# A change to a kernel

A Trainium2 kernel in Tile for eight cores. Each change is traced through the code before it is run; then its result is given, and at the end why.

## The inputs

From the reference program:

~~~python
D_MODEL = 1024
BATCH = 1
SEQ = 1024
DEPTH = 1
GRID_W = 64
N_HEADS = 8
HEAD_DIM = 64
ATTN_WIDTH = N_HEADS * HEAD_DIM
CONV_WIDTH = D_MODEL // 2
CONV_K = 3
WIN_ROWS_MAX = 8
WIN_COLS = 16
Q_COL_BLOCK = 16
KEY_COL_SPAN = 32
D_FF = 4 * D_MODEL
EPS = 1e-6
NEG_INF = -1e30
PROJ_SPLITS = [ATTN_WIDTH, ATTN_WIDTH, ATTN_WIDTH, CONV_WIDTH, CONV_WIDTH, CONV_WIDTH, D_MODEL]
PROJ_WIDTH = 3 * ATTN_WIDTH + 3 * CONV_WIDTH + 2 * D_MODEL
kernel_name = "hybrid_natten2d_shortconv_gated_encoder"
_drawn_inputs = setup_float32
def setup_float32(seed: int = 0) -> dict:
    key = jax.random.key(0)
    ks = jax.random.split(key, 16)
    f32 = jnp.float32
    def nrm(k, shape, scale):
        return jax.random.normal(k, shape, f32) * scale
    return {
        "x": nrm(ks[0], (BATCH, SEQ, D_MODEL), 1.0),
        "norm1_g": 1.0 + nrm(ks[1], (DEPTH, D_MODEL), 0.02),
        "w_in": nrm(ks[2], (DEPTH, D_MODEL, PROJ_WIDTH), D_MODEL ** -0.5),
        "q_norm_g": 1.0 + nrm(ks[3], (DEPTH, HEAD_DIM), 0.02),
        "k_norm_g": 1.0 + nrm(ks[4], (DEPTH, HEAD_DIM), 0.02),
        "rpb": nrm(ks[5], (DEPTH, N_HEADS, 2 * WIN_ROWS_MAX - 1, 2 * WIN_COLS - 1), 0.5),
        "conv_w": nrm(ks[6], (DEPTH, CONV_K, CONV_WIDTH), CONV_K ** -0.5),
        "w_attn_branch": nrm(ks[7], (DEPTH, ATTN_WIDTH, D_MODEL), ATTN_WIDTH ** -0.5),
        "w_conv_branch": nrm(ks[8], (DEPTH, CONV_WIDTH, D_MODEL), CONV_WIDTH ** -0.5),
        "w_o": nrm(ks[9], (DEPTH, D_MODEL, D_MODEL), D_MODEL ** -0.5),
        "norm2_g": 1.0 + nrm(ks[10], (DEPTH, D_MODEL), 0.02),
        "w_mlp_in": nrm(ks[11], (DEPTH, D_MODEL, D_FF), D_MODEL ** -0.5),
        "w_mlp_out": nrm(ks[12], (DEPTH, D_FF, D_MODEL), D_FF ** -0.5),
    }
def setup_float32(seed=0):
    import zlib
    import numpy as np
    out = dict(_drawn_inputs(seed))
    spreads = {}
    factors = {'norm1_g': 2.842, 'q_norm_g': 22.906, 'k_norm_g': 28.354, 'norm2_g': 12.19, 'rpb': 34.065}
    for name, (base, spread) in spreads.items():
        noise = np.random.default_rng([zlib.crc32(name.encode()), seed]).standard_normal(out[name].shape)
        drawn = base * np.exp(spread * noise) if base else spread * noise
        out[name] = __import__('jax').numpy.asarray(drawn.astype(out[name].dtype))
    for name, factor in factors.items():
        out[name] = (out[name] * factor).astype(out[name].dtype)
    return out
def setup_inputs():
    return {k: jnp.asarray(v).astype(jnp.bfloat16) for k, v in setup_float32(0).items()}
~~~

## The kernel

This version passes the check below.

~~~python
import contextlib
from concourse import bass, mybir
from concourse.libnrt import (
    PhysicalAddress,
    get_dma_mask_from_physical,
    logical_to_physical_core_id,
)
BF = mybir.dt.bfloat16
F32 = mybir.dt.float32
ALU = mybir.AluOpType
ACT = mybir.ActivationFunctionType
AX = mybir.AxisListType
PSUM = bass.MemoryType.PSUM
DRAM = bass.MemoryType.DRAM
GROUP = [list(range(8))]
ARMS = 256
EPS = 1e-6
NEG = -1e30
def input_shard_spec():
    eight = ("core_a", "core_b", "hbm")
    return {
        "x": (None, eight, None),
        "rpb": (None, eight, None, None),
        "conv_w": (None, None, eight),
        "w_mlp_in": (None, None, "hbm"),
        "w_mlp_out": (None, "hbm", None),
    }
def phys(arm, rank):
    lg = arm.logical - arm.logical % 8 + rank
    return logical_to_physical_core_id(lg, arm.node_id_4, trn_type="TRN2")
def bits(mask):
    return [e for e in range(16) if mask >> e & 1]
def kernel(tc, ins, outs):
    nc = tc.nc
    with contextlib.ExitStack() as es:
        build(tc, nc, ins, outs, es)
def build(tc, nc, ins, outs, es):
    x = ins["x"][0]
    w_in = ins["w_in"][0]
    out = outs[0][0]
    w_mi = ins["w_mlp_in"][0]
    w_mo = ins["w_mlp_out"][0]
    cst = es.enter_context(tc.tile_pool(name="cst", bufs=1))
    wts = es.enter_context(tc.tile_pool(name="wts", bufs=1))
    act = es.enter_context(tc.tile_pool(name="act", bufs=1))
    wrk = es.enter_context(tc.tile_pool(name="wrk", bufs=2))
    sml = es.enter_context(tc.tile_pool(name="sml", bufs=4))
    dram = es.enter_context(tc.tile_pool(name="scr", bufs=1, space=DRAM))
    ps = es.enter_context(tc.tile_pool(name="ps", bufs=8, space=PSUM))
    E = mybir.EngineType
    man = contextlib.ExitStack()
    man.enter_context(tc.manual_schedule(engines={E.PE, E.Activation, E.DVE, E.Pool, E.SP}))
    xall = act.tile([128, 2, 8, 512], BF, name="xall")
    msall3 = act.tile([128, 8, 2], F32, name="msall")
    msall = msall3[:, :, 0]
    rs = msall3[:, :, 1]
    oown = act.tile([128, 8, 64], BF, name="oown")
    yown = act.tile([128, 4, 128], BF, name="yown")
    npeer = act.tile([128, 8, 128], BF, name="npeer")
    prec = act.tile([128, 1024], BF, name="prec")
    chunks = ((0, 512), (512, 768), (768, 1024))
    gaths = []
    for i, (c0, c1) in enumerate(chunks):
        gath = act.tile([128, 8, c1 - c0], BF, name=f"gath{i}")
        gaths.append(gath)
    xo = cst.tile([128, 1024], BF, name="xo")
    nc.sync.dma_start(xo[:, 0:512], x[:, 0:512])
    nc.scalar.dma_start(xo[:, 512:1024], x[:, 512:1024])
    pr1 = cst.tile([8, 128], BF, name="pr1")
    prm = cst.tile([24, 128], BF, name="prm")
    prq = cst.tile([2, 128], BF, name="prq")
    rp = cst.tile([15, 128], BF, name="rp")
    warm = cst.tile([128, 512], BF, name="warm")
    nc.vector.memset(warm[:], 0.0)
    nc.vector.memset(rp[:], 0.0)
    nc.vector.memset(prq[:], 0.0)
    nc.vector.memset(prm[:], 0.0)
    warm1 = cst.tile([128, 1], BF, name="warm1")
    nc.vector.memset(warm1[:], 1.0)
    onesb = cst.tile([128, 128], BF, name="onesb")
    nc.vector.memset(onesb[:], 1.0)
    onesf = cst.tile([64, 128], F32, name="onesf")
    nc.vector.memset(onesf[:], 1.0)
    mhalf = cst.tile([128, 8], F32, name="mhalf")
    nc.vector.memset(mhalf[:], -0.5)
    tiny = cst.tile([128, 1], F32, name="tiny")
    nc.vector.memset(tiny[:], 0.0)
    pid_sp = nc.sync.partition_id()
    pid_act = nc.scalar.partition_id()
    wqkv = wts.tile([128, 8, 192], BF, name="wqkv")
    wcv = wts.tile([128, 8, 192], BF, name="wcv")
    src = w_in[:, 0:3072].rearrange("(k p) (s n) -> p k s n", p=128, s=6)
    for k in range(8):
        eng = nc.scalar if k % 2 == 0 else nc.sync
        pid = pid_act if k % 2 == 0 else pid_sp
        eng.dma_start(
            wqkv[:, k, :].rearrange("p (s j) -> p s j", s=3),
            src[:, k, 0:3, bass.ds(pid * 64, 64)],
        )
    dummy = cst.tile([128, 1], F32, name="dummy")
    nc.scalar.activation(dummy[:], tiny[:], ACT.Exp)
    nc.gpsimd.dma_start(pr1[:], ins["norm1_g"][0].rearrange("(k p) -> k p", p=128))
    nc.gpsimd.dma_start(prq[0:1, 0:64], ins["q_norm_g"][0:1])
    nc.gpsimd.dma_start(prq[1:2, 0:64], ins["k_norm_g"][0:1])
    idf = cst.tile([128, 128], F32, name="idf")
    nc.gpsimd.memset(idf[:], 0.0)
    nc.gpsimd.affine_select(out=idf[:], in_=idf[:], compare_op=ALU.not_equal, fill=1.0, base=0, pattern=[[-1, 128]], channel_multiplier=1)
    idb = cst.tile([128, 128], BF, name="idb")
    nc.vector.tensor_copy(idb[:], idf[:])
    nc.gpsimd.dma_start(rp[:, 48:79], ins["rpb"][0, 0])
    cc = es.enter_context(
        tc.collective(
            replica_groups=GROUP,
            shared_outs=[xall[:], msall3[:], oown[:], yown[:], npeer[:], prec[:]] + [g[:] for g in gaths],
            sems=10,
        )
    )
    wscr = dram.tile([15, 128], BF, name="wscr")
    nc.gpsimd.dma_start(wscr[:], rp[:])
    pw = ps.tile([128, 512], F32, name="ps")
    def keep_warm(n):
        for _ in range(n):
            nc.tensor.matmul(pw[:], warm[:, 0:128], warm[:], start=True, stop=True)
    keep_warm(6)
    pp0 = ps.tile([128, 8], BF, name="ps")
    nc.tensor.transpose(pp0[:], pr1[:], idb[0:8, 0:8])
    g1 = cst.tile([128, 8], F32, name="g1")
    nc.vector.tensor_copy(g1[:], pp0[:])
    xoT = act.tile([128, 8, 128], BF, name="xoT")
    pus = []
    for h in range(2):
        pu = ps.tile([128, 4, 128], BF, name="ps")
        for k in range(4):
            nc.tensor.transpose(pu[:, k, :], xo[:, (h * 4 + k) * 128 : (h * 4 + k + 1) * 128], idb[:])
        pus.append(pu)
    junk = cst.tile([128, 512], BF, name="junk")
    junk2 = cst.tile([128, 512], BF, name="junk2")
    ssa = cst.tile([128, 1], F32, name="ssa")
    ssb = cst.tile([128, 1], F32, name="ssb")
    msb = cst.tile([128, 1], F32, name="msb")
    mro = cst.tile([128, 2], F32, name="mro")
    rso = mro[:, 1:2]
    for h in range(2):
        nc.vector.tensor_copy(xoT[:, 4 * h : 4 * h + 4, :], pus[h][:])
    nc.scalar.activation(junk[:], xo[:, 512:1024], ACT.Square, accum_out=ssa[:])
    nc.vector.tensor_tensor_reduce(junk2[:], xo[:, 0:512], xo[:, 0:512], 1.0, 0.0, ALU.mult, ALU.add, ssb[:])
    nc.vector.tensor_scalar(msb[:], ssb[:], 1.0 / 1024, EPS, ALU.mult, ALU.add)
    def gather_half(h):
        inc = cc.remote_dma_broadcast_einops(
            xall[:, h], xoT[:, h * 4 : h * 4 + 4, :].rearrange("p k n -> p (k n)"), remote_sem=cc.sems[7 + h], repeat="R p f -> S p R f"
        )
        cc.wait_inc(cc.sems[7 + h], inc, acquire=[xall[:, h]])
    gather_half(0)
    flip = cst.tile([64, 128], BF, name="flip")
    nc.gpsimd.memset(flip[:], 0.0)
    nc.gpsimd.affine_select(out=flip[:].rearrange("p (a b) -> p a b", a=2), in_=flip[:].rearrange("p (a b) -> p a b", a=2), compare_op=ALU.not_equal, fill=1.0, base=-63, pattern=[[0, 2], [1, 64]], channel_multiplier=1)
    for k in range(5):
        nc.vector.tensor_scalar(wqkv[:, k, :], wqkv[:, k, :], g1[:, k : k + 1], None, ALU.mult)
    nc.vector.tensor_scalar(mro[:, 0:1], ssa[:], 1.0 / 1024, msb[:], ALU.mult, ALU.add)
    nc.gpsimd.tensor_tensor(rso, mro[:, 0:1], mhalf[:, 0:1], ALU.pow)
    inc = cc.remote_dma_broadcast_einops(msall3[:], mro[:], remote_sem=cc.sems[9], repeat="R p f -> S p R f")
    cc.wait_inc(cc.sems[9], inc, acquire=[msall3[:]])
    gather_half(1)
    msk = cst.tile([128, 64], F32, name="msk")
    mskb = cst.tile([128, 64], BF, name="mskb")
    sent = nc.gpsimd.memset(msk[:], 0.0).ins
    toep = cst.tile([64, 15, 64], BF, name="toep")
    wap = wscr[:]
    nc.gpsimd.dma_start(toep[:], bass.AP(wap.tensor, wap.offset, [[1, 64], [128, 15], [1, 64]]))
    for h in (0, 64):
        nc.gpsimd.affine_select(out=msk[h : h + 64, 0:48], in_=msk[h : h + 64, 0:48], compare_op=ALU.is_ge, fill=NEG, base=8, pattern=[[1, 48]], channel_multiplier=-1)
        nc.gpsimd.affine_select(out=msk[h : h + 64, 16:64], in_=msk[h : h + 64, 16:64], compare_op=ALU.is_ge, fill=NEG, base=7 - 16, pattern=[[-1, 48]], channel_multiplier=1)
    nc.gpsimd.dma_start(prm[18:21, 0:64], ins["conv_w"][0])
    nc.gpsimd.dma_start(prm[8:16, :], ins["norm2_g"][0].rearrange("(k p) -> k p", p=128))
    loads = []
    def wload(dst, srcap, after=None):
        ins_ = nc.sync.dma_start(dst, srcap).ins
        dep = after if after is not None else (loads[-3] if len(loads) >= 3 else None)
        if dep is not None:
            tc.add_manual_dep(ins_, dep.name, mybir.DependencyInfo(mybir.DependencyClass.Sync, mybir.DependencyReason.DATA))
        loads.append(ins_)
    for k in range(8):
        wload(
            wcv[:, k, :].rearrange("p (s j) -> p s j", s=3),
            src[:, k, 3:6, bass.ds(pid_sp * 64, 64)],
            after=sent,
        )
    wgt = wts.tile([128, 8, 2048], BF, name="wgt")
    gsrc = w_in[:, 3072:5120].rearrange("(k p) n -> p k n", p=128)
    wa = wts.tile([128, 4, 1024], BF, name="wa")
    wc = wts.tile([128, 4, 1024], BF, name="wc")
    wo = wts.tile([128, 8, 1024], BF, name="wo")
    wmi = wts.tile([128, 8, 2048], BF, name="wmi")
    for c in (0, 2, 1, 3):
        for h in range(2):
            f = c * 512 + h * 256
            wload(wgt[:, :, f : f + 256], gsrc[:, :, f : f + 256])
    for dst, nm in ((wc, "w_conv_branch"), (wa, "w_attn_branch")):
        bsrc = ins[nm][0].rearrange("(k p) n -> p k n", p=128)
        for h in range(2):
            wload(dst[:, 2 * h : 2 * h + 2, :], bsrc[:, 2 * h : 2 * h + 2, :])
    osrc = ins["w_o"][0].rearrange("(k p) n -> p k n", p=128)
    for h in range(4):
        wload(wo[:, 2 * h : 2 * h + 2, :], osrc[:, 2 * h : 2 * h + 2, :])
    misrc = w_mi.rearrange("(k p) n -> p k n", p=128)
    for h in range(8):
        wload(wmi[:, :, h * 256 : h * 256 + 256], misrc[:, :, h * 256 : h * 256 + 256])
    diag = cst.tile([128, 128], BF, name="diag")
    nc.vector.tensor_scalar(diag[:], idb[:], rso, None, ALU.mult)
    pq0 = ps.tile([128, 2], BF, name="ps")
    nc.tensor.transpose(pq0[:], prq[:], idb[0:2, 0:2])
    keep_warm(12)
    prb = ps.tile([128, 512], F32, name="ps")
    nc.tensor.matmul(prb[:, 0:128], onesb[:], diag[:], start=True, stop=True)
    rb = cst.tile([128, 128], F32, name="rb")
    nc.scalar.copy(rb[:], prb[:, 0:128])
    keep_warm(4)
    uT = act.tile([128, 8, 128], BF, name="uT")
    for k in range(8):
        nc.vector.scalar_tensor_tensor(uT[:, k, :], xoT[:, k, :], g1[:, k : k + 1], rb[:], ALU.mult, ALU.mult)
    pg = cst.tile([128, 24], F32, name="pg")
    g2 = pg[:, 8:16]
    cwf = pg[0:64, 18:21]
    gqk = cst.tile([64, 1], F32, name="gqk")
    grow = cst.tile([128, 64], F32, name="grow")
    gg = cst.tile([128, 2], F32, name="gg")
    nc.vector.tensor_copy(gg[:], pq0[:])
    nc.vector.scalar_tensor_tensor(gqk[:], gg[0:64, 0:1], 8.0, gg[0:64, 1:2], ALU.mult, ALU.mult)
    dg = cst.tile([64, 64], F32, name="dg")
    nc.vector.tensor_scalar(dg[:], idf[0:64, 0:64], gqk[:], None, ALU.mult)
    for k in range(5, 8):
        nc.vector.tensor_scalar(wqkv[:, k, :], wqkv[:, k, :], g1[:, k : k + 1], None, ALU.mult)
    def qk_gain():
        pq1 = ps.tile([128, 512], F32, name="ps")
        nc.tensor.matmul(pq1[:, 0:64], onesf[:], dg[:], start=True, stop=True)
        nc.scalar.copy(grow[:], pq1[:, 0:64])
    def small_vectors():
        pq0 = ps.tile([128, 24], BF, name="ps")
        nc.tensor.transpose(pq0[:], prm[:], idb[0:24, 0:24])
        nc.vector.tensor_copy(pg[:], pq0[:])
    rs2 = cst.tile([128, 8], F32, name="rs2")
    nc.vector.reciprocal(rs2[:], msall)
    em = cst.tile([128, 8], F32, name="em")
    nc.vector.tensor_scalar(em[:], msall, 64 * EPS, None, ALU.mult)
    btab = cst.tile([128, 16, 64], BF, name="btab")
    bint = cst.tile([128, 9, 64], BF, name="bint")
    def bias_table():
        nc.vector.tensor_copy(mskb[:], msk[:])
        nc.vector.memset(bint[0:64, 8, :], NEG)
        nc.vector.memset(bint[64:128, 0, :], NEG)
        for d0, dn in ((0, 8), (8, 7)):
            pt = ps.tile([128, 8, 64], F32, name="ps")
            nc.tensor.matmul(pt[:, 0:dn, :], flip[:], toep[:, d0 : d0 + dn, :], start=True, stop=False)
            nc.tensor.matmul(pt[:, 0:dn, :], idb[:], mskb[:].unsqueeze(1).to_broadcast([128, dn, 64]), start=False, stop=True)
            for h in (0, 1):
                sl = slice(64 * h, 64 * h + 64)
                nc.scalar.copy(btab[sl, d0 + h : d0 + h + dn, :], pt[sl, 0:dn, :])
    def bias_inner():
        nc.gpsimd.tensor_copy(bint[0:64, 0:8, :], btab[0:64, 3:11, :])
        nc.gpsimd.tensor_copy(bint[64:128, 1:9, :], btab[64:128, 4:12, :])
    vt = act.tile([128, 8, 64], BF, name="vt")
    qT = act.tile([64, 1024], BF, name="qT")
    kT = act.tile([64, 1024], BF, name="kT")
    zT = act.tile([64, 1026], BF, name="zT")
    cT = act.tile([64, 1024], BF, name="cT")
    nc.vector.memset(zT[:, 0:1], 0.0)
    nc.vector.memset(zT[:, 1025:1026], 0.0)
    hold = {}
    def xs(t, k):
        return xall[:, k // 4, t, (k % 4) * 128 : (k % 4 + 1) * 128]
    def qkv(t2, h):
        if h == 0:
            hold["j", t2] = ps.tile([128, 2, 256], F32, name="ps")
        pj = hold["j", t2]
        for i in range(2):
            for k in range(4 * h, 4 * h + 4):
                nc.tensor.matmul(pj[:, i, 0:192], xs(2 * t2 + i, k), wqkv[:, k, :], start=i == 0 and k == 0, stop=i == 1 and k == 7)
    def qkv_e(t2):
        pj = hold["j", t2]
        sq = wrk.tile([128, 2, 128], F32, name="sq")
        nc.scalar.activation(sq[:], pj[:, :, 0:128], ACT.Square)
        s2 = sml.tile([128, 4], F32, name="s2")
        nc.vector.tensor_reduce(s2[:], sq[:].rearrange("p i (a b) -> p (i a) b", a=2), axis=AX.X, op=ALU.add)
        m2 = sml.tile([128, 2, 2], F32, name="m2")
        nc.vector.tensor_tensor(
            m2[:],
            s2[:].rearrange("p (i a) -> p i a", a=2),
            em[:, 2 * t2 : 2 * t2 + 2].unsqueeze(2).to_broadcast([128, 2, 2]),
            ALU.add,
        )
        r2 = sml.tile([128, 4], F32, name="r2")
        nc.gpsimd.tensor_tensor(r2[:], m2[:].rearrange("p i a -> p (i a)"), mhalf[:, 0:4], ALU.pow)
        for i in range(2):
            t = 2 * t2 + i
            nc.scalar.mul(vt[:, t, :], pj[:, i, 128:192], rs[:, t : t + 1])
        hold["r", t2] = r2
    def qkv_e2(t2):
        pj = hold["j", t2]
        r2 = hold["r", t2]
        qk = wrk.tile([128, 2, 128], BF, name="qk", bufs=4)
        nc.vector.tensor_tensor(
            qk[:, :, 0:64],
            pj[:, :, 0:64],
            r2[:].rearrange("p (i a) -> p i a", a=2)[:, :, 0:1].to_broadcast([128, 2, 64]),
            ALU.mult,
        )
        for i in range(2):
            nc.vector.scalar_tensor_tensor(qk[:, i, 64:128], pj[:, i, 64:128], r2[:, 2 * i + 1 : 2 * i + 2], grow[:], ALU.mult, ALU.mult)
        hold["k", t2] = qk
    def qkv_t(t2):
        qk = hold["k", t2]
        ts = slice(t2 * 256, t2 * 256 + 256)
        pq = ps.tile([128, 2, 128], BF, name="ps")
        for i in range(2):
            nc.tensor.transpose(pq[:, i, :], qk[:, i, :], idb[:])
        nc.vector.tensor_copy(qT[:, ts], pq[0:64].rearrange("p a b -> p (a b)"))
        nc.vector.tensor_copy(kT[:, ts], pq[64:128].rearrange("p a b -> p (a b)"))
    def cv(t):
        pj = ps.tile([128, 512], F32, name="ps")
        for k in range(8):
            nc.tensor.matmul(pj[:, 0:192], xs(t, k), wcv[:, k, :], start=k == 0, stop=k == 7)
        hold["p", t] = pj
    def cv_e(t):
        pj = hold["p", t]
        cm = wrk.tile([128, 64], F32, name="cm", bufs=4)
        nc.scalar.mul(cm[:], pj[:, 64:128], rs2[:, t : t + 1])
        cz = wrk.tile([128, 128], BF, name="cz", bufs=4)
        nc.scalar.mul(cz[:, 0:64], pj[:, 0:64], rs[:, t : t + 1])
        hold["c", t] = cz, cm
    def cv_z(t):
        pj = hold["p", t]
        cz, cm = hold["c", t]
        nc.vector.tensor_tensor(cz[:, 64:128], pj[:, 128:192], cm[:], ALU.mult)
    def cv_t(t):
        cz, _ = hold["c", t]
        pz = ps.tile([128, 128], BF, name="ps")
        nc.tensor.transpose(pz[:], cz[:], idb[:])
        nc.scalar.copy(cT[:, t * 128 : (t + 1) * 128], pz[0:64, :])
        nc.scalar.copy(zT[:, 1 + t * 128 : 129 + t * 128], pz[64:128, :])
    osend = act.tile([128, 8, 64], BF, name="osend")
    att = {}
    def geom(p):
        r = 2 * p
        return r, 4 <= r <= 10, min(max(r - 4, 0), 8)
    def att_s(p):
        r, inner, s = geom(p)
        n = 576 if inner else 512
        q = qT[:, p * 128 : (p + 1) * 128]
        sb = wrk.tile([128, 576], F32, name="sb")
        pa = ps.tile([128, 512], F32, name="ps")
        nc.tensor.matmul(pa[:], q, kT[:, s * 64 : s * 64 + 512], start=True, stop=True)
        mx = sml.tile([128, 1], F32, name="mx")
        if inner:
            pb = ps.tile([128, 512], F32, name="ps")
            nc.tensor.matmul(pb[:, 0:64], q, kT[:, s * 64 + 512 : s * 64 + 576], start=True, stop=True)
            bias = bint[:].rearrange("p a b -> p (a b)")
            m0 = sml.tile([128, 1], F32, name="m0")
            nc.vector.tensor_tensor_reduce(sb[:, 0:512], pa[:], bias[:, 0:512], -1.0, 3.0e38, ALU.add, ALU.min, m0[:])
            nc.vector.tensor_tensor_reduce(sb[:, 512:576], pb[:, 0:64], bias[:, 512:576], -1.0, m0[:], ALU.add, ALU.min, mx[:])
        else:
            d0 = s - r + 7
            bias = btab[:, d0 : d0 + 8, :].rearrange("p a b -> p (a b)")
            nc.vector.tensor_tensor_reduce(sb[:, 0:512], pa[:], bias, -1.0, 3.0e38, ALU.add, ALU.min, mx[:])
        att[p] = sb, mx, n
    def att_e(p):
        sb, mx, n = att[p]
        pe = wrk.tile([128, 576], BF, name="pe")
        ls = sml.tile([128, 1], F32, name="ls")
        nc.scalar.activation(pe[:, 0:n], sb[:, 0:n], ACT.Exp, bias=mx[:], scale=-1.0, accum_out=ls[:])
        att[p] = (pe, ls)
    def att_t(p):
        r, inner, s = geom(p)
        pe, ls = att[p]
        pt = ps.tile([128, 5, 128], BF, name="ps")
        pT = wrk.tile([128, 5, 128], BF, name="pT")
        for b in range(4):
            nc.tensor.transpose(pt[:, b, :], pe[:, b * 128 : (b + 1) * 128], idb[:])
        if inner:
            nc.tensor.transpose(pt[0:64, 4, :], pe[:, 512:576], idb[:])
        nc.vector.tensor_copy(pT[:, 0:4, :], pt[:, 0:4, :])
        if inner:
            nc.vector.tensor_copy(pT[0:64, 4, :], pt[0:64, 4, :])
        rl = sml.tile([128, 1], F32, name="rl")
        nc.vector.reciprocal(rl[:], ls[:])
        att[p] = (pT, rl)
    def att_o(p):
        r, inner, s = geom(p)
        pT, rl = att[p]
        po = ps.tile([128, 512], F32, name="ps")
        for b in range(4):
            nc.tensor.matmul(po[:, 0:64], pT[:, b, :], vt[:, s // 2 + b, :], start=b == 0, stop=b == 3 and not inner)
        if inner:
            nc.tensor.matmul(po[:, 0:64], pT[0:64, 4, :], vt[0:64, s // 2 + 4, :], start=False, stop=True)
        nc.scalar.mul(osend[:, p, :], po[:, 0:64], rl[:])
    gt = act.tile([128, 16, 128], BF, name="gt")
    gps = {}
    def gate(i):
        grp = (0, 2, 1, 3)[i // 4]
        j = i % 4
        if j == 0:
            gps[0] = ps.tile([128, 4, 128], F32, name="ps")
        pg_ = gps[0]
        c = (grp * 4 + j) * 128
        for k in range(8):
            nc.tensor.matmul(pg_[:, j, :], wgt[:, k, c : c + 128], uT[:, k, :], start=k == 0, stop=k == 7)
        if j == 3:
            nc.scalar.activation(gt[:, grp * 4 : grp * 4 + 4, :], pg_[:], ACT.Tanh, scale=0.5)
    ysend = act.tile([64, 8, 128], BF, name="ysend")
    yf = ysend[:].rearrange("p a b -> p (a b)")
    def conv_steps(h):
        o, e = h * 512, h * 512 + 512
        ca = wrk.tile([64, 512], F32, name="ca")
        cb = wrk.tile([64, 512], F32, name="cb")
        return [
            lambda: nc.vector.tensor_scalar(ca[:], zT[:, o:e], cwf[:, 0:1], None, ALU.mult),
            lambda: nc.vector.scalar_tensor_tensor(cb[:], zT[:, o + 1 : e + 1], cwf[:, 1:2], ca[:], ALU.mult, ALU.add),
            lambda: nc.vector.scalar_tensor_tensor(ca[:], zT[:, o + 2 : e + 2], cwf[:, 2:3], cb[:], ALU.mult, ALU.add),
            lambda: nc.vector.tensor_tensor(yf[:, o:e], ca[:], cT[:, o:e], ALU.mult),
        ]
    def conv_pool(h):
        o, e = h * 512, h * 512 + 512
        ca = wrk.tile([64, 512], F32, name="ca")
        cb = wrk.tile([64, 512], F32, name="cb")
        cd = wrk.tile([64, 512], F32, name="cd", bufs=1)
        nc.gpsimd.tensor_scalar(ca[:], zT[:, o:e], cwf[:, 0:1], None, ALU.mult)
        nc.gpsimd.tensor_scalar(cb[:], zT[:, o + 1 : e + 1], cwf[:, 1:2], None, ALU.mult)
        nc.gpsimd.tensor_scalar(cd[:], zT[:, o + 2 : e + 2], cwf[:, 2:3], None, ALU.mult)
        nc.gpsimd.tensor_tensor(ca[:], ca[:], cb[:], ALU.add)
        nc.gpsimd.tensor_tensor(cb[:], ca[:], cd[:], ALU.add)
        nc.gpsimd.tensor_tensor(yf[:, o:e], cb[:], cT[:, o:e], ALU.mult)
    def wcv_scale(ks, on_act):
        for k in ks:
            if on_act:
                nc.scalar.mul(wcv[:, k, :], wcv[:, k, :], g1[:, k : k + 1])
            else:
                nc.vector.tensor_scalar(wcv[:, k, :], wcv[:, k, :], g1[:, k : k + 1], None, ALU.mult)
    for t2 in range(4):
        qkv(t2, 0)
    qk_gain()
    qkv(0, 1)
    wcv_scale((0, 1), False)
    qkv_e(0)
    qkv(1, 1)
    wcv_scale((2, 3), False)
    qkv_e(1)
    qkv(2, 1)
    wcv_scale((4, 5), False)
    qkv_e2(0)
    wcv_scale((6, 7), False)
    qkv_e(2)
    qkv(3, 1)
    qkv_e(3)
    qkv_e2(1)
    bias_table()
    cv(0)
    qkv_t(0)
    cv(1)
    qkv_t(1)
    cv_e(0)
    cv_z(0)
    qkv_e2(2)
    cv(2)
    cv_e(1)
    cv_z(1)
    bias_inner()
    gates_left = list(range(16))
    def fill(n):
        for _ in range(min(n, len(gates_left))):
            gate(gates_left.pop(0))
    steps = []
    for p in range(8):
        att_s(p)
        if p == 0:
            qkv_e2(3)
            small_vectors()
        t = p + 2
        if t < 8:
            cv_e(t)
        att_e(p)
        if p > 0:
            att_t(p - 1)
        if t < 8:
            cv_z(t)
        for f in steps[:2]:
            f()
        del steps[:2]
        if p < 2:
            qkv_t(p + 2)
        if p < 5:
            cv(p + 3)
            fill(1 if p > 0 else 0)
        else:
            fill(3)
        if p == 0:
            cv_t(0)
            cv_t(1)
        if t < 8:
            cv_t(t)
        if t == 4:
            conv_pool(0)
        if t == 7:
            steps = conv_steps(1)
        if p > 0:
            att_o(p - 1)
    fill(2)
    for f in steps:
        f()
    att_t(7)
    fill(1)
    att_o(7)
    fill(16)
    for arm in tc.SwitchCoreId([mybir.EngineType.Pool], n=ARMS):
        me = arm.logical % 8
        taken = 0
        transfers = []
        order = sorted(range(8), key=lambda d: len(bits(get_dma_mask_from_physical(arm.pa.phys, phys(arm, d)))))
        for d in order:
            free = bits(get_dma_mask_from_physical(arm.pa.phys, phys(arm, d)) & ~taken)[:2]
            mask = sum(1 << e for e in free)
            taken |= mask
            pa = PhysicalAddress.from_phys(phys(arm, d))
            transfers.append(
                bass.RemoteDMATransfer(
                    dma_engine_mask=mask,
                    src=bass.Src(ysend[:, d, :]),
                    dst=bass.Dst(yown[64 * (me % 2) : 64 * (me % 2) + 64, me // 2, :], rid=pa.rid, pnc=pa.pnc, write_sem=cc.sems[0].sem),
                )
            )
        cc.remote_dma_fused(transfers)
    cc.wait_inc(cc.sems[0], 16, acquire=[yown[:]])
    inc = cc.remote_dma_broadcast_einops(oown[:], osend[:], remote_sem=cc.sems[1], rearrange="R P S F -> S P R F")
    cc.wait_inc(cc.sems[1], inc, acquire=[oown[:]])
    tok = cst.tile([128, 1], F32, name="tok")
    sent2 = nc.gpsimd.memset(tok[:], 0.0).ins
    wmo = wts.tile([128, 16, 1024], BF, name="wgt")
    mosrc = w_mo.rearrange("(k p) n -> p k n", p=128)
    for c in range(8):
        wload(wmo[:, c * 2 : c * 2 + 2, :], mosrc[:, c * 2 : c * 2 + 2, :], after=sent2 if c < 3 else None)
    mg = act.tile([128, 8, 128], BF, name="ysend")
    mb = []
    for g in range(2):
        pyb = ps.tile([128, 4, 128], F32, name="ps")
        for j in range(4):
            c = (g * 4 + j) * 128
            for k in range(4):
                nc.tensor.matmul(pyb[:, j, :], wc[:, k, c : c + 128], yown[:, k, :], start=k == 0, stop=k == 3)
        m = wrk.tile([128, 4, 128], F32, name="ca")
        nc.vector.scalar_tensor_tensor(m[:], gt[:, 8 + g * 4 : 12 + g * 4, :], 1.0, pyb[:], ALU.add, ALU.mult)
        mb.append(m)
    oT = act.tile([128, 4, 128], BF, name="oT")
    pt = ps.tile([128, 8, 128], BF, name="ps")
    of = oown[:].rearrange("p a b -> p (a b)")
    for b in range(4):
        nc.tensor.transpose(pt[:, b, :], of[:, b * 128 : (b + 1) * 128], idb[:])
    nc.vector.tensor_copy(oT[:], pt[:, 0:4, :])
    for g in range(4):
        pya = ps.tile([128, 2, 128], F32, name="ps")
        for j in range(2):
            c = (g * 2 + j) * 128
            for k in range(4):
                nc.tensor.matmul(pya[:, j, :], wa[:, k, c : c + 128], oT[:, k, :], start=k == 0, stop=k == 3)
        ma = wrk.tile([128, 2, 128], F32, name="sq")
        nc.vector.scalar_tensor_tensor(ma[:], gt[:, g * 2 : g * 2 + 2, :], 1.0, pya[:], ALU.add, ALU.mult)
        nc.vector.tensor_tensor(mg[:, g * 2 : g * 2 + 2, :], ma[:], mb[g // 2][:, g % 2 * 2 : g % 2 * 2 + 2, :], ALU.add)
    x1 = act.tile([128, 8, 128], BF, name="qT")
    n1 = act.tile([128, 8, 128], BF, name="kT")
    sq1 = act.tile([128, 8, 128], BF, name="zT")
    def by_halves(banks, w, rhs):
        for half in range(2):
            for b, bank in enumerate(banks):
                for j in range(4):
                    c = (b * 4 + j) * 128
                    for k in range(4 * half, 4 * half + 4):
                        nc.tensor.matmul(bank[:, j, :], w[:, k, c : c + 128], rhs[:, k, :], start=j == 0 and k == 0, stop=j == 3 and k == 7)
    pos = []
    for g in range(2):
        po = ps.tile([128, 4, 128], F32, name="ps")
        pos.append(po)
    by_halves(pos, wo, mg)
    for g in range(2):
        gs = slice(g * 4, g * 4 + 4)
        nc.vector.scalar_tensor_tensor(x1[:, gs, :], pos[g][:], 0.5, xoT[:, gs, :], ALU.mult, ALU.add)
        for k in range(g * 4, g * 4 + 4):
            if k % 2:
                nc.scalar.mul(n1[:, k, :], x1[:, k, :], g2[:, k : k + 1])
            else:
                nc.vector.tensor_scalar(n1[:, k, :], x1[:, k, :], g2[:, k : k + 1], None, ALU.mult)
        nc.gpsimd.tensor_tensor(sq1[:, gs, :], x1[:, gs, :], x1[:, gs, :], ALU.mult)
    n_pair = 16
    for arm in tc.SwitchCoreId([mybir.EngineType.Pool], n=ARMS):
        me = arm.logical % 8
        pa = PhysicalAddress.from_phys(phys(arm, me ^ 1))
        mask = get_dma_mask_from_physical(arm.pa.phys, phys(arm, me ^ 1))
        assert len(bits(mask)) == n_pair
        cc.remote_dma(npeer[:], n1[:], remote_sem=cc.sems[2], pid=pa.pnc, routing_id=pa.rid, dma_engine_mask=mask)
    cc.wait_inc(cc.sems[2], n_pair, acquire=[npeer[:]])
    def relu2(ph, h, g):
        rl = wrk.tile([128, 4, 128], F32, name="sb")
        nc.vector.tensor_scalar(rl[:], ph[:], 0.0, None, ALU.max)
        nc.scalar.activation(h[:, g * 4 : g * 4 + 4, :], rl[:], ACT.Square)
    def mlp_in(n, h):
        phs = []
        for g in range(2):
            ph = ps.tile([128, 4, 128], F32, name="ps")
            phs.append(ph)
        by_halves(phs, wmi, n)
        for g in range(2):
            relu2(phs[g], h, g)
        for g in range(2, 4):
            ph = ps.tile([128, 4, 128], F32, name="ps")
            for j in range(4):
                c = (g * 4 + j) * 128
                for k in range(8):
                    nc.tensor.matmul(ph[:, j, :], wmi[:, k, c : c + 128], n[:, k, :], start=k == 0, stop=k == 7)
            relu2(ph, h, g)
    ho = wts.tile([128, 16, 128], BF, name="wa")
    hp = wts.tile([128, 16, 128], BF, name="wo")
    mlp_in(n1, ho)
    pm = ps.tile([128, 512], F32, name="ps")
    for k in range(8):
        nc.tensor.matmul(pm[:, 0:1], sq1[:, k, :], warm1[:], start=k == 0, stop=k == 7)
    msq = sml.tile([128, 1], F32, name="msq")
    nc.vector.tensor_scalar(msq[:], pm[:, 0:1], 1.0 / 1024, EPS, ALU.mult, ALU.add)
    rr = cst.tile([128, 1], F32, name="rr")
    nc.vector.reciprocal(rr[:], msq[:])
    px = ps.tile([128, 1024], BF, name="ps")
    for k in range(8):
        nc.tensor.transpose(px[:, k * 128 : (k + 1) * 128], x1[:, k, :], idb[:])
    x1t = cst.tile([128, 1024], BF, name="xo")
    nc.scalar.copy(x1t[:], px[:])
    mlp_in(npeer, hp)
    psend = act.tile([128, 1024], BF, name="cT")
    for c in range(2):
        pp = ps.tile([128, 512], F32, name="ps")
        for k in range(16):
            nc.tensor.matmul(pp[:], hp[:, k, :], wmo[:, k, c * 512 : (c + 1) * 512], start=k == 0, stop=k == 15)
        nc.scalar.copy(psend[:, c * 512 : (c + 1) * 512], pp[:])
    for arm in tc.SwitchCoreId([mybir.EngineType.Pool], n=ARMS):
        me = arm.logical % 8
        pa = PhysicalAddress.from_phys(phys(arm, me ^ 1))
        mask = get_dma_mask_from_physical(arm.pa.phys, phys(arm, me ^ 1))
        cc.remote_dma(prec[:], psend[:], remote_sem=cc.sems[3], pid=pa.pnc, routing_id=pa.rid, dma_engine_mask=mask)
    cc.wait_inc(cc.sems[3], n_pair, acquire=[prec[:]])
    rx = wts.tile([128, 1024], F32, name="wc")
    for c0, c1 in ((0, 512), (512, 1024)):
        nc.vector.scalar_tensor_tensor(rx[:, c0:c1], prec[:, c0:c1], rr[:], x1t[:, c0:c1], ALU.mult, ALU.add)
    root = pid_sp == 0
    man.close()
    es.enter_context(tc.manual_schedule(engines={E.PE, E.Activation, E.DVE, E.Pool}))
    stores = []
    for i, (c0, c1) in enumerate(chunks):
        pp = ps.tile([128, 512], F32, name="ps")
        for k in range(16):
            nc.tensor.matmul(pp[:, 0 : c1 - c0], ho[:, k, :], wmo[:, k, c0:c1], start=k == 0, stop=k == 15)
        gath = gaths[i]
        nc.vector.scalar_tensor_tensor(gath[:, 0, :], pp[:, 0 : c1 - c0], rr[:], rx[:, c0:c1], ALU.mult, ALU.add)
        sem = cc.sems[4 + i]
        for arm in tc.SwitchCoreId([mybir.EngineType.Pool], n=ARMS):
            me = arm.logical % 8
            if me:
                pa = PhysicalAddress.from_phys(phys(arm, 0))
                mask = get_dma_mask_from_physical(arm.pa.phys, phys(arm, 0))
                cc.remote_dma(gath[:, me, :], gath[:, 0, :], remote_sem=sem, pid=pa.pnc, routing_id=pa.rid, dma_engine_mask=mask)
            else:
                total = sum(len(bits(get_dma_mask_from_physical(phys(arm, r), arm.pa.phys))) for r in range(1, 8))
                cc.wait_inc(sem, total, acquire=[gath[:]])
        st = nc.sync.dma_start(out[:, c0:c1].rearrange("(r p) n -> p r n", p=128), gath[:], cond=root).ins
        for other in stores:
            tc.declare_no_dep(st, other, reason="other columns of the output")
        stores.append(st)
~~~

## The check

Each version is built for the chip and then run in the instruction-level simulator with its race detector on. The run must end, and the outputs must be finite and agree with the reference within bounds. A version can fail by a data race, a semaphore race, a deadlock, NaN or inf, wrong values, a read of memory that it has not written, or a refusal by the build. The simulator fills memory that was never written with NaN and refuses most reads of bytes that still belong to an earlier tile. Tile gives a tile its slot at its first write; tiles of one tag take their slots in the order in which the code first writes them, while other ready work may be reordered; a deadlock over slots is found when the kernel is built.

## Change 1, to the kernel above

~~~diff
--- before.py
+++ after.py
@@ -58,7 +58,7 @@
     yown = act.tile([128, 4, 128], BF, name="yown")
     npeer = act.tile([128, 8, 128], BF, name="npeer")
     prec = act.tile([128, 1024], BF, name="prec")
-    chunks = ((0, 512), (512, 768), (768, 1024))
+    chunks = ((0, 256), (256, 512), (512, 768), (768, 1024))
     gaths = []
     for i, (c0, c1) in enumerate(chunks):
         gath = act.tile([128, 8, c1 - c0], BF, name=f"gath{i}")
@@ -112,7 +112,7 @@
         tc.collective(
             replica_groups=GROUP,
             shared_outs=[xall[:], msall3[:], oown[:], yown[:], npeer[:], prec[:]] + [g[:] for g in gaths],
-            sems=10,
+            sems=13,
         )
     )
     wscr = dram.tile([15, 128], BF, name="wscr")
@@ -147,9 +147,9 @@
     nc.vector.tensor_scalar(msb[:], ssb[:], 1.0 / 1024, EPS, ALU.mult, ALU.add)
     def gather_half(h):
         inc = cc.remote_dma_broadcast_einops(
-            xall[:, h], xoT[:, h * 4 : h * 4 + 4, :].rearrange("p k n -> p (k n)"), remote_sem=cc.sems[7 + h], repeat="R p f -> S p R f"
+            xall[:, h], xoT[:, h * 4 : h * 4 + 4, :].rearrange("p k n -> p (k n)"), remote_sem=cc.sems[8 + h], repeat="R p f -> S p R f"
         )
-        cc.wait_inc(cc.sems[7 + h], inc, acquire=[xall[:, h]])
+        cc.wait_inc(cc.sems[8 + h], inc, acquire=[xall[:, h]])
     gather_half(0)
     flip = cst.tile([64, 128], BF, name="flip")
     nc.gpsimd.memset(flip[:], 0.0)
@@ -158,8 +158,8 @@
         nc.vector.tensor_scalar(wqkv[:, k, :], wqkv[:, k, :], g1[:, k : k + 1], None, ALU.mult)
     nc.vector.tensor_scalar(mro[:, 0:1], ssa[:], 1.0 / 1024, msb[:], ALU.mult, ALU.add)
     nc.gpsimd.tensor_tensor(rso, mro[:, 0:1], mhalf[:, 0:1], ALU.pow)
-    inc = cc.remote_dma_broadcast_einops(msall3[:], mro[:], remote_sem=cc.sems[9], repeat="R p f -> S p R f")
-    cc.wait_inc(cc.sems[9], inc, acquire=[msall3[:]])
+    inc = cc.remote_dma_broadcast_einops(msall3[:], mro[:], remote_sem=cc.sems[10], repeat="R p f -> S p R f")
+    cc.wait_inc(cc.sems[10], inc, acquire=[msall3[:]])
     gather_half(1)
     msk = cst.tile([128, 64], F32, name="msk")
     mskb = cst.tile([128, 64], BF, name="mskb")
@@ -175,7 +175,7 @@
     loads = []
     def wload(dst, srcap, after=None):
         ins_ = nc.sync.dma_start(dst, srcap).ins
-        dep = after if after is not None else (loads[-3] if len(loads) >= 3 else None)
+        dep = after if after is not None else (loads[-4] if len(loads) >= 4 else None)
         if dep is not None:
             tc.add_manual_dep(ins_, dep.name, mybir.DependencyInfo(mybir.DependencyClass.Sync, mybir.DependencyReason.DATA))
         loads.append(ins_)
@@ -194,17 +194,19 @@
     for c in (0, 2, 1, 3):
         for h in range(2):
             f = c * 512 + h * 256
-            wload(wgt[:, :, f : f + 256], gsrc[:, :, f : f + 256])
+            for k in (0, 4):
+                wload(wgt[:, k : k + 4, f : f + 256], gsrc[:, k : k + 4, f : f + 256])
     for dst, nm in ((wc, "w_conv_branch"), (wa, "w_attn_branch")):
         bsrc = ins[nm][0].rearrange("(k p) n -> p k n", p=128)
-        for h in range(2):
-            wload(dst[:, 2 * h : 2 * h + 2, :], bsrc[:, 2 * h : 2 * h + 2, :])
+        for k in range(4):
+            wload(dst[:, k, :], bsrc[:, k, :])
     osrc = ins["w_o"][0].rearrange("(k p) n -> p k n", p=128)
-    for h in range(4):
-        wload(wo[:, 2 * h : 2 * h + 2, :], osrc[:, 2 * h : 2 * h + 2, :])
+    for k in range(8):
+        wload(wo[:, k, :], osrc[:, k, :])
     misrc = w_mi.rearrange("(k p) n -> p k n", p=128)
     for h in range(8):
-        wload(wmi[:, :, h * 256 : h * 256 + 256], misrc[:, :, h * 256 : h * 256 + 256])
+        for k in (0, 4):
+            wload(wmi[:, k : k + 4, h * 256 : h * 256 + 256], misrc[:, k : k + 4, h * 256 : h * 256 + 256])
     diag = cst.tile([128, 128], BF, name="diag")
     nc.vector.tensor_scalar(diag[:], idb[:], rso, None, ALU.mult)
     pq0 = ps.tile([128, 2], BF, name="ps")
@@ -238,16 +240,15 @@
         pq0 = ps.tile([128, 24], BF, name="ps")
         nc.tensor.transpose(pq0[:], prm[:], idb[0:24, 0:24])
         nc.vector.tensor_copy(pg[:], pq0[:])
+    btab = cst.tile([128, 16, 64], BF, name="btab")
+    bint = cst.tile([128, 9, 64], BF, name="bint")
+    nc.vector.memset(bint[0:64, 8, :], NEG)
+    nc.vector.memset(bint[64:128, 0, :], NEG)
     rs2 = cst.tile([128, 8], F32, name="rs2")
     nc.vector.reciprocal(rs2[:], msall)
     em = cst.tile([128, 8], F32, name="em")
     nc.vector.tensor_scalar(em[:], msall, 64 * EPS, None, ALU.mult)
-    btab = cst.tile([128, 16, 64], BF, name="btab")
-    bint = cst.tile([128, 9, 64], BF, name="bint")
     def bias_table():
-        nc.vector.tensor_copy(mskb[:], msk[:])
-        nc.vector.memset(bint[0:64, 8, :], NEG)
-        nc.vector.memset(bint[64:128, 0, :], NEG)
         for d0, dn in ((0, 8), (8, 7)):
             pt = ps.tile([128, 8, 64], F32, name="ps")
             nc.tensor.matmul(pt[:, 0:dn, :], flip[:], toep[:, d0 : d0 + dn, :], start=True, stop=False)
@@ -407,27 +408,27 @@
             nc.scalar.activation(gt[:, grp * 4 : grp * 4 + 4, :], pg_[:], ACT.Tanh, scale=0.5)
     ysend = act.tile([64, 8, 128], BF, name="ysend")
     yf = ysend[:].rearrange("p a b -> p (a b)")
-    def conv_steps(h):
-        o, e = h * 512, h * 512 + 512
-        ca = wrk.tile([64, 512], F32, name="ca")
-        cb = wrk.tile([64, 512], F32, name="cb")
+    def conv_steps(o, e):
+        n = e - o
+        ca = wrk.tile([64, n], F32, name="da", bufs=1)
+        cb = wrk.tile([64, n], F32, name="db", bufs=1)
         return [
             lambda: nc.vector.tensor_scalar(ca[:], zT[:, o:e], cwf[:, 0:1], None, ALU.mult),
             lambda: nc.vector.scalar_tensor_tensor(cb[:], zT[:, o + 1 : e + 1], cwf[:, 1:2], ca[:], ALU.mult, ALU.add),
             lambda: nc.vector.scalar_tensor_tensor(ca[:], zT[:, o + 2 : e + 2], cwf[:, 2:3], cb[:], ALU.mult, ALU.add),
             lambda: nc.vector.tensor_tensor(yf[:, o:e], ca[:], cT[:, o:e], ALU.mult),
         ]
-    def conv_pool(h):
-        o, e = h * 512, h * 512 + 512
+    def conv_pool(o, e):
+        n = e - o
         ca = wrk.tile([64, 512], F32, name="ca")
-        cb = wrk.tile([64, 512], F32, name="cb")
+        cb = wrk.tile([64, 512], F32, name="cb", bufs=1)
         cd = wrk.tile([64, 512], F32, name="cd", bufs=1)
-        nc.gpsimd.tensor_scalar(ca[:], zT[:, o:e], cwf[:, 0:1], None, ALU.mult)
-        nc.gpsimd.tensor_scalar(cb[:], zT[:, o + 1 : e + 1], cwf[:, 1:2], None, ALU.mult)
-        nc.gpsimd.tensor_scalar(cd[:], zT[:, o + 2 : e + 2], cwf[:, 2:3], None, ALU.mult)
-        nc.gpsimd.tensor_tensor(ca[:], ca[:], cb[:], ALU.add)
-        nc.gpsimd.tensor_tensor(cb[:], ca[:], cd[:], ALU.add)
-        nc.gpsimd.tensor_tensor(yf[:, o:e], cb[:], cT[:, o:e], ALU.mult)
+        nc.gpsimd.tensor_scalar(ca[:, 0:n], zT[:, o:e], cwf[:, 0:1], None, ALU.mult)
+        nc.gpsimd.tensor_scalar(cb[:, 0:n], zT[:, o + 1 : e + 1], cwf[:, 1:2], None, ALU.mult)
+        nc.gpsimd.tensor_scalar(cd[:, 0:n], zT[:, o + 2 : e + 2], cwf[:, 2:3], None, ALU.mult)
+        nc.gpsimd.tensor_tensor(ca[:, 0:n], ca[:, 0:n], cb[:, 0:n], ALU.add)
+        nc.gpsimd.tensor_tensor(cb[:, 0:n], ca[:, 0:n], cd[:, 0:n], ALU.add)
+        nc.gpsimd.tensor_tensor(yf[:, o:e], cb[:, 0:n], cT[:, o:e], ALU.mult)
     def wcv_scale(ks, on_act):
         for k in ks:
             if on_act:
@@ -446,6 +447,7 @@
     qkv(2, 1)
     wcv_scale((4, 5), False)
     qkv_e2(0)
+    nc.vector.tensor_copy(mskb[:], msk[:])
     wcv_scale((6, 7), False)
     qkv_e(2)
     qkv(3, 1)
@@ -467,75 +469,78 @@
     def fill(n):
         for _ in range(min(n, len(gates_left))):
             gate(gates_left.pop(0))
+    def send_y():
+        for arm in tc.SwitchCoreId([mybir.EngineType.Pool], n=ARMS):
+            me = arm.logical % 8
+            taken = 0
+            transfers = []
+            order = sorted(range(8), key=lambda d: len(bits(get_dma_mask_from_physical(arm.pa.phys, phys(arm, d)))))
+            for d in order:
+                free = bits(get_dma_mask_from_physical(arm.pa.phys, phys(arm, d)) & ~taken)[:2]
+                mask = sum(1 << e for e in free)
+                taken |= mask
+                pa = PhysicalAddress.from_phys(phys(arm, d))
+                transfers.append(
+                    bass.RemoteDMATransfer(
+                        dma_engine_mask=mask,
+                        src=bass.Src(ysend[:, d, :]),
+                        dst=bass.Dst(yown[64 * (me % 2) : 64 * (me % 2) + 64, me // 2, :], rid=pa.rid, pnc=pa.pnc, write_sem=cc.sems[0].sem),
+                    )
+                )
+            cc.remote_dma_fused(transfers, local_sem=cc.sems[11])
+        cc.wait_inc(cc.sems[0], 16, acquire=[yown[:]])
+    cvs = {0: (3,), 1: (4, 5), 2: (6,), 3: (7,)}
+    evs = {0: (2,), 1: (3,), 2: (4, 5), 3: (6,), 4: (7,)}
+    fills = (0, 0, 1, 2, 2, 3, 3, 2)
     steps = []
     for p in range(8):
         att_s(p)
         if p == 0:
             qkv_e2(3)
             small_vectors()
-        t = p + 2
-        if t < 8:
+        for t in evs.get(p, ()):
             cv_e(t)
         att_e(p)
         if p > 0:
             att_t(p - 1)
-        if t < 8:
+        for t in evs.get(p, ()):
             cv_z(t)
-        for f in steps[:2]:
+        for f in steps:
             f()
-        del steps[:2]
+        steps = []
+        if p == 5:
+            send_y()
         if p < 2:
             qkv_t(p + 2)
-        if p < 5:
-            cv(p + 3)
-            fill(1 if p > 0 else 0)
-        else:
-            fill(3)
+        for t in cvs.get(p, ()):
+            cv(t)
+        fill(fills[p])
         if p == 0:
             cv_t(0)
             cv_t(1)
-        if t < 8:
+        for t in evs.get(p, ()):
             cv_t(t)
-        if t == 4:
-            conv_pool(0)
-        if t == 7:
-            steps = conv_steps(1)
+        if p == 2:
+            conv_pool(0, 512)
+        if p == 3:
+            conv_pool(512, 768)
+        if p == 4:
+            steps = conv_steps(768, 1024)
         if p > 0:
             att_o(p - 1)
-    fill(2)
-    for f in steps:
-        f()
+    fill(1)
     att_t(7)
     fill(1)
     att_o(7)
-    fill(16)
-    for arm in tc.SwitchCoreId([mybir.EngineType.Pool], n=ARMS):
-        me = arm.logical % 8
-        taken = 0
-        transfers = []
-        order = sorted(range(8), key=lambda d: len(bits(get_dma_mask_from_physical(arm.pa.phys, phys(arm, d)))))
-        for d in order:
-            free = bits(get_dma_mask_from_physical(arm.pa.phys, phys(arm, d)) & ~taken)[:2]
-            mask = sum(1 << e for e in free)
-            taken |= mask
-            pa = PhysicalAddress.from_phys(phys(arm, d))
-            transfers.append(
-                bass.RemoteDMATransfer(
-                    dma_engine_mask=mask,
-                    src=bass.Src(ysend[:, d, :]),
-                    dst=bass.Dst(yown[64 * (me % 2) : 64 * (me % 2) + 64, me // 2, :], rid=pa.rid, pnc=pa.pnc, write_sem=cc.sems[0].sem),
-                )
-            )
-        cc.remote_dma_fused(transfers)
-    cc.wait_inc(cc.sems[0], 16, acquire=[yown[:]])
     inc = cc.remote_dma_broadcast_einops(oown[:], osend[:], remote_sem=cc.sems[1], rearrange="R P S F -> S P R F")
     cc.wait_inc(cc.sems[1], inc, acquire=[oown[:]])
+    cc.wait_inc(cc.sems[11], 16, acquire_for_writing=[ysend[:]], block_collective=True)
     tok = cst.tile([128, 1], F32, name="tok")
     sent2 = nc.gpsimd.memset(tok[:], 0.0).ins
     wmo = wts.tile([128, 16, 1024], BF, name="wgt")
     mosrc = w_mo.rearrange("(k p) n -> p k n", p=128)
-    for c in range(8):
-        wload(wmo[:, c * 2 : c * 2 + 2, :], mosrc[:, c * 2 : c * 2 + 2, :], after=sent2 if c < 3 else None)
+    for k in range(16):
+        wload(wmo[:, k, :], mosrc[:, k, :], after=sent2 if k < 4 else None)
     mg = act.tile([128, 8, 128], BF, name="ysend")
     mb = []
     for g in range(2):
@@ -547,6 +552,7 @@
         m = wrk.tile([128, 4, 128], F32, name="ca")
         nc.vector.scalar_tensor_tensor(m[:], gt[:, 8 + g * 4 : 12 + g * 4, :], 1.0, pyb[:], ALU.add, ALU.mult)
         mb.append(m)
+    fill(16)
     oT = act.tile([128, 4, 128], BF, name="oT")
     pt = ps.tile([128, 8, 128], BF, name="ps")
     of = oown[:].rearrange("p a b -> p (a b)")
@@ -660,7 +666,9 @@
             if me:
                 pa = PhysicalAddress.from_phys(phys(arm, 0))
                 mask = get_dma_mask_from_physical(arm.pa.phys, phys(arm, 0))
-                cc.remote_dma(gath[:, me, :], gath[:, 0, :], remote_sem=sem, pid=pa.pnc, routing_id=pa.rid, dma_engine_mask=mask)
+                cc.remote_dma(gath[:, me, :], gath[:, 0, :], remote_sem=sem, pid=pa.pnc, routing_id=pa.rid, dma_engine_mask=mask, local_sem=cc.sems[12])
+                if i == len(chunks) - 1:
+                    cc.wait_inc(cc.sems[12], len(chunks) * len(bits(mask)), acquire_for_writing=[g[:] for g in gaths], block_collective=True)
             else:
                 total = sum(len(bits(get_dma_mask_from_physical(phys(arm, r), arm.pa.phys))) for r in range(1, 8))
                 cc.wait_inc(sem, total, acquire=[gath[:]])
~~~

### Trace

1. The diff in order.
 - `chunks` goes from three to four pieces, so there are four `gath` tiles, each [128, 8, 256] BF.
 - `sems=13`: `gather_half` moves to sems 8 and 9, `msall3` to 10; 11 and 12 are new local semaphores.
 - `wload` depends on `loads[-4]`; the weight loads are split into smaller ones (`wgt`, `wc`, `wa`, `wo`, `wmi`, later `wmo`).
 - The `bint` memsets and the `mskb` copy move earlier.
 - `conv_steps` and `conv_pool` take column ranges; tags `da`, `db` are new with bufs=1, and `cb` gets bufs=1.
 - `send_y` becomes a function called at p == 5, with `local_sem=cc.sems[11]`.
 - `cvs`, `evs`, `fills` replace the arithmetic on p; the tail fills become `fill(1)`, `fill(1)`, and `fill(16)` goes behind the `mb` loop.
 - A wait on sems[11] guards `ysend`; a wait on sems[12] guards the `gath` tiles on cores other than 0.

2. Semaphore indices. Used are 0 (y), 1 (o), 2 (npeer), 3 (prec), 4+i with i = 0..3, so 4 to 7, then 8, 9, 10, 11, 12. That is 13 distinct indices for `sems=13`. No index is shared by two streams.

3. Weight loads. `wgt` halves k 0:4 and 4:8 over eight 256-column blocks cover [8, 2048]. `wc` and `wa` load k = 0..3, `wo` k = 0..7, `wmo` k = 0..15. Every destination byte is still covered. The first `loads[-4]` use falls after eight `wcv` loads, so the index exists. Closed.

4. Bias. Are `mskb` and the edge of `bint` written before use? `mskb` is copied behind `qkv_e2(0)`, before `bias_table()`; `msk` is produced by Pool instructions written much earlier. The `bint` memsets touch [0:64, 8] and [64:128, 0]; `bias_inner` writes [0:64, 0:8] and [64:128, 1:9]. Together they fill the tile. Closed.

5. Convolution schedule. `cv` runs for 0, 1, 2 before the loop, then p=0: 3, p=1: 4 and 5, p=2: 6, p=3: 7. `cv_e` takes p=0: 2, p=1: 3, p=2: 4 and 5, p=3: 6, p=4: 7. Each `cv(t)` precedes its `cv_e(t)`.
 - `conv_pool(0, 512)` at p == 2 reads `zT` up to column 513. Column 513 is written by `cv_t(4)`, issued just before.
 - `conv_pool(512, 768)` at p == 3 reads up to column 769, the first column of t = 6; `cv_t(6)` is just before.
 - `conv_steps(768, 1024)` is built at p == 4 behind `cv_t(7)` and run at p == 5; column 1025 is the memset one.
 - `send_y()` at p == 5 follows `for f in steps`, so all 1024 columns of `yf` have writers ahead of it. Closed.

6. PSUM slots. Do the two `cv` banks per trip exhaust eight slots? Entering p = 2 the held banks are those of t = 4 and 5. The trip then takes pa, pb, the transpose bank, cv 6, the gate bank, two pz banks and po. Banks 4 and 5 go at `cv_z`, whose DVE operations wait only on work written earlier. Live across a point are at most a few cv banks, the gate bank and temporaries. No forward wait closes a cycle.

7. Tag `ca`: two `conv_pool` calls and then two `m` tiles, bufs=2. The `m` tiles reuse the slots after the Pool chain has ended. `cb` and `cd` with bufs=1 are used serially by Pool. Closed.

8. Sends. `send_y` gives two engines to each of eight destinations if the masks allow, so 16 increments meet both the remote and the local wait of 16. `mg` reuses tag `ysend`, first written after the sems[11] wait. For `gath`, the local wait on sems[12] totals four sends times the mask size. How the builder treats `block_collective` is not in the printed lines.

9. The gates. `fills = (0, 0, 1, 2, 2, 3, 3, 2)` runs to 0, 0, 1, 3, 5, 8, 11, 13. The tail adds `fill(1)` for 14 and `fill(1)` for 15. Gates 0 to 14 are therefore issued. Before the change the count was 4 + 9 = 13, then `fill(2)` and `fill(1)`, 16 in all. Is gate 15 needed before the moved `fill(16)`?

10. Gate 15 has `grp = (0, 2, 1, 3)[3] = 3` and `j = 3`. The activation that writes `gt[:, grp * 4 : grp * 4 + 4, :]`, that is `gt[:, 12:16, :]`, runs only under `if j == 3`. Gates 12, 13, 14 only fill the PSUM bank. So `gt[:, 12:16, :]` has no write until gate 15.

11. Who reads it? In the `mb` loop, `gt[:, 8 + g * 4 : 12 + g * 4, :]` is read. For g = 0 it is 8:12, group 2, written at gate 7. For g = 1 it is 12:16. That instruction is written before `fill(16)`, which stands behind the loop. Tile's dependency here is read then write, so the Tanh is made to wait for the read, not the other way round. On DVE the read goes first on every schedule.

12. What does it meet? `gt` is a single tile of its own name in a bufs=1 pool, so no earlier tile filled those bytes: they were never written. The simulator holds NaN there.

13. A second look at the late gate: it reads `wgt`, whose slot `wmo` (`name="wgt"`) takes, with loads written before `fill(16)`. Does that deadlock? The release waits for gate 15 on PE. PE reaches it after the two `pyb` groups, which need `wc`, `yown` and free banks, none of them from `wmo`. The SP loads just wait. With per-engine order there is no cycle; a builder that ordered slots across engines as written would find one, but no printed line shows that.

14. Weighing. The conv ranges, semaphores and slots close. The fault that is certain is the read of `gt[:, 12:16, :]` in the g = 1 trip before gate 15 has produced it. It is a read of never-written memory, and a slot deadlock at `wmo` is the lesser possibility. The forecast is a failure by an unwritten read.

Verdict before the run: it reads memory that it has not written, or goes out of bounds (chance of passing: 3 in 100).

### Result

The version read memory that it had not written, or went out of bounds.

~~~text
concourse.bass_interp.WorkerFailure: Worker process crashed during simulation: 1 (exit code 1), 2 (exit code 1), 3 (exit code 1), 4 (exit code 1), 5 (exit code 1), 6 (exit code 1), 8 (exit code 1)
Worker 1 raised RuntimeError: Attempt to read data for sbuf tensor gt_371 (id: 67) accessed memory that's uninitialized
(The other workers' errors are in this exception's `raised`, and on stderr.)
~~~

## Trying a fix

Steps 9 to 11 found this fault. The message's sbuf tensor `gt_371` is `gt`; worker 1 is one of seven that crashed. The read is the g = 1 slice `gt[:, 12:16, :]`, so gate 15, the last one left, must be written ahead of the `mb` loop.

~~~diff
--- before.py
+++ after.py
@@ -543,4 +543,5 @@
         wload(wmo[:, k, :], mosrc[:, k, :], after=sent2 if k < 4 else None)
     mg = act.tile([128, 8, 128], BF, name="ysend")
+    fill(16)
     mb = []
     for g in range(2):
@@ -553,5 +554,4 @@
         nc.vector.scalar_tensor_tensor(m[:], gt[:, 8 + g * 4 : 12 + g * 4, :], 1.0, pyb[:], ALU.add, ALU.mult)
         mb.append(m)
-    fill(16)
     oT = act.tile([128, 4, 128], BF, name="oT")
     pt = ps.tile([128, 8, 128], BF, name="ps")
~~~

With `fill(16)` ahead of the loop, the Tanh for `gt[:, 12:16, :]` precedes its reader, which now waits for it. Gates 3, 7 and 11 already cover the other groups. Gate 15 needs no new PSUM bank and reads `wgt` earlier than before, so the slot for `wmo` is freed no later. The remaining risk is a fault hidden until now in the local semaphore waits on sems[11] and sems[12] or in the final gather. Chance of passing: 83 in 100.

The patched version passed the check.

The run confirms that this order cures the fault, and it shows no second one; the patched version was not run on a chip. Gate 15 gives up its place behind the `pyb` groups; the rest of the change stays. "must be written ahead of the `mb` loop" is too strong: ahead of the g = 1 read is enough, for instance between the two trips, or with the second `fill(1)` of the tail as `fill(2)`.

## Why change 1 failed

The rule is the check's: most reads of never-written memory are refused, this one among them, and Tile keeps the order of the code between a read and a later write of the same bytes. In the first kernel `fill(2)`, `fill(1)` and `fill(16)` all stood before the loop, and no gate was left by then. By the code, a chip would be harmed too: it would use leftover bytes in `mb[1]` (not run).

The trace in hindsight. Steps 9 to 11 decided it, and step 12 adds that no earlier tile filled those bytes. The doubt in step 13, a slot deadlock between `wmo` and the late gate on tag `wgt`, is settled: the failure came during simulation, so the build found no cycle, and the patched version still keeps gate 15 behind the `wmo` loads. Step 8 left `block_collective` open: it makes the wait run on Pool and hold this collective's later sends, signals and waits. The patched version keeps those waits unchanged.

To carry over. When deferred work such as `fill(16)` moves past a consumer, count the items issued before that consumer and check which slice the last, batched write covers and who reads it in between.
